# A change to a kernel

A Trainium2 kernel in Tile. Each change is traced through the code before it is run; then its result is given, and at the end why.

## The inputs

From the reference program:

~~~python
D_MODEL = 1024
BATCH = 1
SEQ = 256
DEPTH = 2
HEAD_DIM = 64
MEM_DIM = D_MODEL // 4
MEM_HEADS = MEM_DIM // HEAD_DIM
MEM_LEN = 256
FOX_DIM = D_MODEL - MEM_DIM
FOX_HEADS = FOX_DIM // HEAD_DIM
CONV_DIM = D_MODEL - MEM_DIM
CONV_WIDTH = 31
Q_BLOCK = 128
D_FF = ((8 * D_MODEL // 3 + 127) // 128) * 128
N_EXPERTS = 8
TOP_K = 2
EXPERT_FF = 7 * D_MODEL // 2
EXPERT_BLOCK = 128
N_FOX = (DEPTH + 1) // 2
N_CONV = DEPTH // 2
EPS = 1e-6
NEG_INF = -1e30
DEPTH_2 = 1
CHUNK = 64
N_DIFF_HEADS = 4
N_SB_HEADS = 8
DIFF_WIDTH = N_DIFF_HEADS * 2 * HEAD_DIM
SB_WIDTH = N_SB_HEADS * HEAD_DIM
MIX_WIDTH = DIFF_WIDTH + SB_WIDTH
IN_WIDTH = 3 * MIX_WIDTH
D_FF_2 = 4 * D_MODEL
ROPE_THETA = 10000.0
NORM_EPS = 1e-6
N_MOD = 6
_drawn_inputs = setup_inputs
def setup_inputs(seed=0):
    out = dict(first_inputs(seed))
    for name, value in second_inputs(seed + 1).items():
        if name != "x":
            out[name + "_2"] = value
    return out
def setup_inputs(seed=0):
    import zlib
    import numpy as np
    out = dict(_drawn_inputs(seed))
    spreads = {}
    factors = {'norm_mix': 3.631,
     'norm_mem': 8.0,
     'g_mq': 8.0,
     'g_mk': 8.0,
     'fox_g_q': 8.0,
     'fox_g_k': 7.895,
     'conv_b_in': 3.987,
     'conv_dw_b': 3.052,
     'conv_ln_g': 4.541,
     'conv_ln_b': 5.178,
     'ada_b_2': 3.416,
     'mix_norm_g_2': 8.0,
     'lambda_q1_2': 8.0,
     'lambda_k1_2': 8.0,
     'lambda_k2_2': 8.0,
     'diff_subln_g_2': 158.892,
     'ffn_norm_g_2': 18.603,
     'final_norm_g_2': 23.795}
    for name, (base, spread) in spreads.items():
        noise = np.random.default_rng([zlib.crc32(name.encode()), seed]).standard_normal(out[name].shape)
        drawn = base * np.exp(spread * noise) if base else spread * noise
        out[name] = __import__('jax').numpy.asarray(drawn.astype(out[name].dtype))
    for name, factor in factors.items():
        out[name] = (out[name] * factor).astype(out[name].dtype)
    return out
~~~

## The kernel

This version passes the check below. Parts that the changes do not touch are left out, as marked.

~~~python
import math
from contextlib import ExitStack
import numpy as np
import concourse.bass as bass
import concourse.tile as tile
from concourse import mybir
from concourse._compat import with_exitstack
F32 = mybir.dt.float32
F32R = mybir.dt.float32r
BF = mybir.dt.bfloat16
I32 = mybir.dt.int32
U32 = mybir.dt.uint32
# ... lines 13 to 19 left out
T = 256
# ... lines 21 to 29 left out
class Ring:
    def __init__(self, slots):
        self.slots = list(slots)
    def alloc(self, shape, dtype, name):
        pool, tag = s = self.slots.pop(0)
        self.slots.append(s)
# ... lines 36 to 44 left out
class Stream:
    def __init__(self, nc, specs, raw, hi, lo, ahead):
        self.nc, self.specs = nc, specs
        self.raw, self.hi, self.lo, self.ahead = raw, hi, lo, ahead
        self.tiles = {}
        self.units = [(i, a) for i, s in enumerate(specs) for a in range(0, s.a, s.na)]
# ... lines 51 to 56 left out
    def issue(self, n=None):
        while self.nd < (len(self.specs) if n is None else n):
# ... lines 59 to 63 left out
            s = self.specs[self.nd]
            t = self.raw.alloc([128, s.a, s.b], F32, "wraw")
            self.rowner[self.raw.last] = self.nd
            for src, c0, c1 in s.parts:
                self.nc.sync.dma_start(t[:, :, c0:c1], src)
            self.tiles[self.nd] = t
            self.nd += 1
    def prep(self):
# ... lines 72 to 74 left out
        s = self.specs[i]
        r = self.tiles[i][:, a:a + s.na, :]
        h = self.hi.alloc([128, s.na, s.b], F32R, "whi")
        l = self.lo.alloc([128, s.na, s.b], F32R, "wlo")
        nc.scalar.activation(h, r, AF.Copy)
        nc.vector.tensor_tensor(l, r, h.bitcast(F32), op=OP.subtract)
        for key in (self.hi.last, self.lo.last):
            assert self.owner.get(key, -1) < self.ndone, "unit still in use"
            self.owner[key] = self.npr
        self.pairs[self.npr] = (h, l)
        self.npr += 1
        if a + s.na >= s.a:
            del self.tiles[i]
            self.freed = i + 1
            self.issue()
    def run_ahead(self, n=None):
        lim = min(self.ndone + (self.ahead if n is None else n), len(self.units))
        while self.npr < lim and all(self.owner.get(r.slots[0], -1) < self.ndone for r in (self.hi, self.lo)):
            self.prep()
    def take(self, n):
        while self.npr < self.nt + n:
            self.prep()
        u = [self.pairs.pop(self.nt + j) for j in range(n)]
        self.nt += n
        return u
    def grow(self, pool, n):
        self.hi.add([(pool, f"h{i}") for i in range(n)])
        self.lo.add([(pool, f"l{i}") for i in range(n)])
    def shrink(self, pool):
        self.hi.drop(pool)
        self.lo.drop(pool)
    def clear_of(self, pool):
        assert all(self.owner.get((pool, t), -1) < self.ndone for t in
                   [f"{a}{i}" for a in "hl" for i in range(8)])
    def done(self, n):
        self.ndone += n
        self.run_ahead()
def two_blocks(tc, A, out, stop=None):
    nc = tc.nc
    top = ExitStack()
    const = top.enter_context(tc.tile_pool(name="const", bufs=1))
    keep = top.enter_context(tc.tile_pool(name="keep", bufs=1))
    ringA = top.enter_context(tc.tile_pool(name="ringA", bufs=1))
    hlA = top.enter_context(tc.tile_pool(name="hlA", bufs=1))
    psp = top.enter_context(tc.tile_pool(name="psp", bufs=1, space=PSUM))
    dram = top.enter_context(tc.tile_pool(name="dram", bufs=1, space=DRAM))
    top.enter_context(tc.manual_schedule())
    def bank(i, shape=(128, 512)):
        return psp.tile(list(shape), F32, name=f"b{i}", tag=f"b{i}", bufs=1)
    V, S, G, PE = nc.vector, nc.scalar, nc.gpsimd, nc.tensor
    def col(w, c0, n):
        v = w.rearrange("(k p) n -> p k n", p=128)
        if n == 512:
            return [Spec([(v[:, k:k + 4, c0:c0 + n], 0, n)], 4, n, 2) for k in (0, 4)]
        if n == 256:
            return [Spec([(v[:, :, c0:c0 + n], 0, n)], 8, n, 4)]
        return [Spec([(v[:, k:k + 4, c0:c0 + n], 0, n)], 4, n, 2) for k in (0, 4)]
    def rows(w, r0, n):
        return [Spec([(w[r:r + 256, :].rearrange("(c p) n -> p c n", p=128), 0, D)], 2, D, 1)
                for r in range(r0, r0 + n, 256)]
    def blocks(n):
# ... lines 136 to 144 stand in the diff
        return b[-1:] + b[:-1] if b[-1][1] < 512 else b
    def ffn_specs(gs, down, width):
        r, prev = [], None
        for c0, n in ffn_blocks(width):
            for g in gs:
                r += col(g, c0, n)
            if prev is not None:
                r += rows(down, *prev)
            prev = (c0, n)
        return r + rows(down, *prev)
    specs += ffn_specs((A["ffn_w_gate"][0], A["ffn_w_up"][0]), A["ffn_w_down"][0], FFN_W)
    cw = A["conv_w_in"][0]
    cv = cw.rearrange("(k p) n -> p k n", p=128)
    specs += col(A["w_mem_kv"][1], 0, 512)
    for c in range(6):
        if c == MQ_AT:
            specs += col(cw, 1536, 256)
        specs.append(Spec([(cv[:, :, c * 128:c * 128 + 128], 0, 128),
                           (cv[:, :, 768 + c * 128:768 + c * 128 + 128], 128, 256)], 8, 256, 4))
    co = A["conv_w_out"][0]
    specs += rows(co, 768, 256) + rows(co, 0, 768)
    prev = None
    for e in range(NE):
        for c0, n in blocks(EXP_W):
            specs += col(A["moe_w_gate"][0, e], c0, n) + col(A["moe_w_up"][0, e], c0, n)
            if prev is not None:
                specs += rows(*prev)
            prev = (A["moe_w_down"][0, e], c0, n)
    specs += rows(*prev)
    moe_end = len(specs)
    for c0 in (1536, 2048, 2560, 0, 512, 1024):
        specs += col(A["w_in_2"][0], c0, 512)
    specs += rows(A["w_out_2"][0], 512, 512) + rows(A["w_out_2"][0], 0, 512)
    specs += ffn_specs((A["w_ff1_2"][0],), A["w_ff2_2"][0], FF2_W)
    slotsA = [(ringA, f"r{i}") for i in range(4)]
    raw = Ring(slotsA)
    W = Stream(nc, specs, raw, Ring([(hlA, f"h{i}") for i in range(5)]),
               Ring([(hlA, f"l{i}") for i in range(5)]), 4)
    x_in = A["x"][0].rearrange("(b p) d -> b p d", p=128)
    h = keep.tile([128, 2, D], F32, name="h")
    growp = top.enter_context(tc.tile_pool(name="grow", bufs=2))
    def pool(es, name, bufs, side=None):
        return es.enter_context(tc.tile_pool(name=name, bufs=bufs, side=side, reuse_waits="tile"))
    def grow_load(ap, eng=None):
        g = growp.tile([128, D], F32, name="grow")
        (eng or nc.sync).dma_start(g, ap[None, :].to_broadcast([128, D]))
        return g
    nc.sync.dma_start(h[:, 0], x_in[0])
    gmix0 = grow_load(A["norm_mix"][0])
    W.issue(1)
    nc.sync.dma_start(h[:, 1], x_in[1])
    W.issue()
    jp = const.tile([128, 128], I32, name="jp")
    G.iota(jp, pattern=[[1, 128]], base=0, channel_multiplier=-1)
    ident = const.tile([128, 128], F32, name="ident")
    V.tensor_scalar(ident, jp, 0.0, None, op0=OP.is_equal)
    identb = const.tile([128, 128], BF, name="identb")
    V.tensor_scalar(identb, jp, 0.0, None, op0=OP.is_equal)
    causal = const.tile([128, 128], BF, name="causal")
    V.tensor_scalar(causal, jp, 0.0, NEG, op0=OP.is_gt, op1=OP.mult)
# ... lines 205 to 241 left out
    def param_columns():
        b = bank(7)
        PE.transpose(b[:, 0:NR], prm, ident[0:NR, 0:NR])
        S.activation(P, b[:, 0:NR], AF.Copy)
# ... lines 246 to 261 left out
        S.activation(dst, src, AF.Square, accum_out=ss)
# ... lines 263 to 267 left out
    def split(src, hi_, lo_):
        S.activation(hi_, src, AF.Copy)
        V.tensor_tensor(lo_, src, hi_.bitcast(F32), op=OP.subtract)
    def turn(src, n, th, tl, k0, tb, banks):
        for g in range(0, n, 4):
            m = min(4, n - g)
            b = bank(banks[(g // 4) % len(banks)])
            for j in range(m):
                PE.transpose(b[:, j * 128:j * 128 + 128], src[:, (g + j) * 128:(g + j) * 128 + 128], ident)
            v = b.rearrange("p (j t) -> p j t", t=128)[:, 0:m]
            sl = slice(tb * 128, tb * 128 + 128)
            split(v, th[:, k0 + g:k0 + g + m, sl], tl[:, k0 + g:k0 + g + m, sl])
    def mm3(o, xh, xl, wh, wl, first, last):
        PE.matmul(o, xh, wh, start=first, stop=False)
        PE.matmul(o, xl, wh, start=False, stop=False)
        PE.matmul(o, xh, wl, start=False, stop=last)
    def gemm_col(o, xt, n, tbs=(0, 1), outer=False):
        th, tl = xt
        nu = 8 // (4 if n == 256 else 2)
        na = 8 // nu
        def one(u, i, tb):
            wh, wl = u
            for kk in range(na):
                k = i * na + kk
                mm3(o[tb], th[:, k, tb * 128:tb * 128 + 128], tl[:, k, tb * 128:tb * 128 + 128],
                    wh[:, kk, :], wl[:, kk, :], k == 0, k == 7)
        if outer:
            us = W.take(nu)
            for tb in tbs:
                for i, u in enumerate(us):
                    one(u, i, tb)
                    if tb == tbs[-1]:
                        W.done(1)
                    yield
        else:
            for i in range(nu):
                u = W.take(1)[0]
                for tb in tbs:
                    one(u, i, tb)
                    if tb == tbs[-1]:
                        W.done(1)
                    yield
    def gemm_row(o, ht, chunks, first, last, outer=False, tbs=(0, 1)):
# ... lines 311 to 319 left out
        if outer:
            us = W.take(nch)
            for tb in tbs:
                for i, u in enumerate(us):
# ... lines 324 to 326 left out
                    yield
        else:
            for i in range(nch):
                u = W.take(1)[0]
                for tb in tbs:
# ... lines 332 to 334 left out
                    yield
    def run(g):
        for _ in g:
            pass
    class Bg:
        def __init__(self, g=None):
            self.g = g
        def pump(self, n=1):
            for _ in range(n):
                if self.g is None:
                    return
                try:
                    next(self.g)
                except StopIteration:
                    self.g = None
        def finish(self):
            while self.g is not None:
                self.pump()
# ... lines 353 to 355 left out
    def new_xt():
        return (xtp[0].tile([128, 8, T], F32R, name="xth"), xtp[0].tile([128, 8, T], F32R, name="xtl"))
    def norm_only(src, grow, xn=None):
        if xn is None:
            xn = scr.tile([128, D], F32, name="xn")
        row_norm(src, xn, grow)
        return xn
    def norm_turn(src, grow, xt, tb, banks):
        turn(norm_only(src, grow), 8, xt[0], xt[1], 0, tb, banks)
    def heads_stats(pss, nh):
        ss = work.tile([128, 16], F32, name="ssh")
        for i, ps in enumerate(pss):
            sq = work.tile([128, 512], F32, name="sq")
            S.activation(sq[:, 0:nh * 64], ps, AF.Square)
            V.reduce_sum(ss[:, i * nh:i * nh + nh], sq[:, 0:nh * 64].rearrange("p (h d) -> p h d", d=64),
                         axis=AX.X)
        return rstd(ss[:, 0:len(pss) * nh], len(pss) * nh, 64)
    def heads_apply(ps, r, nh, dst):
        V.tensor_tensor(dst, ps.rearrange("p (h d) -> p h d", d=64),
                        r[:, :, None].to_broadcast([128, nh, 64]), op=OP.mult)
    def run_with(g, hooks):
        i = 0
        for _ in g:
            i += 1
            if i in hooks:
                hooks[i]()
    def heads_turn(src, w, nh, gain, dst, tb, b):
        for j in range(nh):
            PE.transpose(b[0:w, j * 128:j * 128 + 128], src[:, j, 0:w], ident)
        S.activation(dst[0:w, :, tb * 128:tb * 128 + 128],
                     b[0:w].rearrange("p (j t) -> p j t", t=128)[:, 0:nh], AF.Copy, scale=gain)
    def soft_head(ap, qT, kT, vv, kd, hq, causal_mask, Lb, O, oc, vcol, rinv, ri, vw=64,
                  copy=None):
        n0 = 128 if causal_mask is not None else 256
        L = bank(Lb)
        PE.matmul(L[:, 0:n0], qT[0:kd, hq, 0:128], kT[0:kd, hq, 0:n0], start=True,
                  stop=causal_mask is None)
        if causal_mask is not None:
            PE.matmul(L[:, 0:128], identb, causal_mask, start=False, stop=True)
        PE.matmul(L[:, n0:n0 + 256], qT[0:kd, hq, 128:256], kT[0:kd, hq, 0:256], start=True,
                  stop=causal_mask is None)
        if causal_mask is not None:
            PE.matmul(L[:, n0 + 128:n0 + 256], identb, causal_mask, start=False, stop=True)
        cell = {}
        def stats():
            mx = work.tile([128, 2], F32, name="mx", bufs=3)
            V.reduce_max(mx[:, 0:1], L[:, 0:n0], axis=AX.X, negate=True)
            V.reduce_max(mx[:, 1:2], L[:, n0:n0 + 256], axis=AX.X, negate=True)
            p = cell["p"] = ap.tile([128, 512], F32, name="p", bufs=3)
            S.activation(p[:, 0:n0], L[:, 0:n0], AF.Exp, bias=mx[:, 0:1], accum_out=rinv[:, 0, ri:ri + 1])
            S.activation(p[:, n0:n0 + 256], L[:, n0:n0 + 256], AF.Exp, bias=mx[:, 1:2],
                         accum_out=rinv[:, 1, ri:ri + 1])
            return second
        def second():
            nb = n0 // 128 + 2
            b = L
            for j in range(nb):
                PE.transpose(b[:, j * 128:j * 128 + 128], cell["p"][:, j * 128:j * 128 + 128], ident)
            pT = ap.tile([128, 512], F32, name="pT")
            (copy or V.tensor_copy)(pT[:, 0:nb * 128], b[:, 0:nb * 128])
            def third():
                n = n0 // 128
# ... lines 418 to 424 stand in the diff
    def o_norm(ap, O, rinv, h0, nh, tb, w=64):
        n = nh * w
        V.reciprocal(rinv[:, tb, h0:h0 + nh], rinv[:, tb, h0:h0 + nh])
        o = ap.tile([128, 512], F32, name="on")
        V.tensor_tensor(o[:, 0:n].rearrange("p (h d) -> p h d", d=w),
                        O[tb][:, 0:n].rearrange("p (h d) -> p h d", d=w),
                        rinv[:, tb, h0:h0 + nh, None].to_broadcast([128, nh, w]), op=OP.mult)
        return o
    def mem_load(i, m):
        g = grow_load(A["norm_mem"][i])
        for tb in range(2):
            nc.sync.dma_start(m[:, tb], A["mem"][0, tb * 128:tb * 128 + 128])
        return g, [m[:, 0], m[:, 1]]
    def mem_norm(gr):
        r = []
        for m in gr[1]:
            ss = work.tile([128, 1], F32, name="ss", bufs=4)
            x = scr.tile([128, D], F32, name="xn")
            S.activation(x, m, AF.Square, accum_out=ss)
            r.append(rstd(ss, 1, D))
        for m, q in zip(gr[1], r):
            V.scalar_tensor_tensor(m, m, q, gr[0], op0=OP.mult, op1=OP.mult)
        return gr[1]
    def mem_kv(i, o, mkT, mv, ap, Tb):
        r = heads_stats([o[tb][:, 0:256] for tb in range(2)], 4)
        for tb in range(2):
            S.activation(mv[:, tb], o[tb][:, 256:512], AF.Copy)
        def apply():
            kn = [ap.tile([128, 4, 64], F32, name="kn") for tb in range(2)]
            for tb in range(2):
                heads_apply(o[tb][:, 0:256], r[:, 4 * tb:4 * tb + 4], 4, kn[tb])
            def fin():
                for tb in range(2):
                    heads_turn(kn[tb], 64, 4, pc(f"gmk{i}", n=64), mkT, tb, bank(Tb[tb]))
            return fin
        return apply
    def mq_heads(i, o, mqT, ap, Tb):
        r = heads_stats(o, 4)
        def apply():
            qn = [ap.tile([128, 4, 64], F32, name="kn") for tb in range(2)]
            for tb in range(2):
                heads_apply(o[tb], r[:, 4 * tb:4 * tb + 4], 4, qn[tb])
            def fin():
                for tb in range(2):
                    heads_turn(qn[tb], 64, 4, gsc[0:64, 1 + i:2 + i], mqT, tb, bank(Tb[tb]))
            return fin
        return apply
    def pipeline(jobs, lag, after={}):
# ... lines 473 to 491 stand in the diff
    ap = pool(ph, "att", 2)
    a1 = pool(ph, "att1", 1)
    u0 = new_xt()
# ... lines 495 to 502 stand in the diff
    mqT = a1.tile([64, 4, T], F32, name="mqT")
    mkT = a1.tile([64, 4, T], F32, name="mkT")
    mv = a1.tile([128, 2, 256], F32, name="mv")
    dwr = [ap.tile([128, 512], F32, name="p", bufs=3) for i in range(2)]
    for i in range(2):
        nc.sync.dma_start(dwr[i][0:31, 0:384], A["conv_dw"][0, :, i * 384:i * 384 + 384])
    cs = a1.tile([128, 2, 12], F32, name="cs")
    ncs = a1.tile([128, 2, 12], F32, name="ncs")
    rinv = op_.tile([128, 2, 16], F32, name="rinv", bufs=1)
    lf = a1.tile([128, 2, 12], F32, name="lf")
    lt = a1.tile([128, 2, 12], F32, name="lt")
    o = [bank(4), bank(5)]
    g = gemm_col([o[0][:, 0:268], o[1][:, 0:268]], u0, 268, outer=True)
    for i in range(4):
        next(g)
    turn(xn1, 8, u0[0], u0[1], 0, 1, [2, 3])
    run(g)
    for tb in range(2):
        V.tensor_tensor(lf[:, tb], o[tb][:, 0:12], bfx, op=OP.add)
    st_ = {}
    st_["mq"] = mq_heads(0, [o[tb][:, 12:268] for tb in range(2)], mqT, ap, (6, 7))
    V.scalar_tensor_tensor(lt, lf, -1.0, lf, op0=OP.mult, op1=OP.max)
    S.activation(lt, lt, AF.Exp, scale=-1.0)
    S.activation(lt, lt, AF.Ln, bias=onec)
    def forget():
        V.scalar_tensor_tensor(lf, lf, 0.0, lt, op0=OP.min, op1=OP.subtract)
# ... lines 529 to 548 stand in the diff
        qas = []
        for tb in range(2):
            qa = ap.tile([128, 8, 66], F32, name="qa")
            G.memset(qa[:, :, 64:66], 1.0)
            if qh[1]:
                G.tensor_copy(qa[:, 0:qh[1], 65], cs[:, tb, qh[0]:qh[0] + qh[1]])
            if kh[1]:
                G.tensor_copy(qa[:, qh[1]:nh, 64], ncs[:, tb, kh[0]:kh[0] + kh[1]])
            qas.append(qa)
# ... lines 558 to 568 stand in the diff
                        heads_turn(qa[:, g:g + 4], 66, 4, P[0:66, R["fgk"]:R["fgk"] + 1],
                                   kT[:, kh[0] + g - qh[1]:kh[0] + g - qh[1] + 4], tb, b)
# ... lines 571 to 577 stand in the diff
    o = [bank(2), bank(3)]
    def turn_mem0(tb):
        turn(mx_[tb], 8, mT[0], mT[1], 0, tb, [4, 5])
    run_with(gemm_col(o, u0, 512), {4: ap_, 6: lambda: turn_mem0(0), 8: fin})
    ap_, fin = qk_block(o, (0, 0), (4, 8))
    OO = {}
# ... lines 584 to 610 stand in the diff
    bg = Bg(bg0())
    bg.pump(3)
    turn_mem0(1)
    ap_()
    bg.pump(2)
    def O_of(half):
        if half not in OO:
# ... lines 618 to 649 stand in the diff
                            acc[tb][n], op=OP.add)
    def out_proj(xt, order, add, norm, turned, acc, bks, more=0):
        es = ExitStack()
        if more:
            hlB = pool(es, "hlB", 1, "right")
            W.grow(hlB, more)
        g = gemm_row(acc, xt, order, False, True, outer=True)
        for i in range(len(order)):
            next(g)
        if more:
            W.shrink(hlB)
        add(acc, 0)
        x0 = norm(0)
        for i in range(min(5, len(order))):
            next(g)
        turned(x0, 0, bks[0:2])
        run(g)
        if more:
            W.clear_of(hlB)
        es.close()
        add(acc, 1)
        x1 = norm(1)
        return lambda: turned(x1, 1, bks[2:4])
    def dump():
        for tb in range(2):
            nc.sync.dma_start(out[0, tb * 128:tb * 128 + 128], h[:, tb])
        lv.close()
        top.close()
# ... lines 678 to 685 stand in the diff
                  lambda x, tb, bk: turn(x, 8, z0[0], z0[1], 0, tb, bk), acc0, (2, 3, 4, 5))
    po.close()
    if stop == "fox":
        t1()
        return dump()
    def ffn(xt, width, gated, t1, finish, tick=lambda: None, free=lambda b: None, near_end=lambda: None):
        with ExitStack() as es:
            fp = pool(es, "ffn", 2)
            acc = [[bank(4), bank(5)], [bank(6), bank(7)]]
            prev = None
            rot = 0
            bl = ffn_blocks(width)
            def ticked(g):
                for _ in g:
                    tick()
            for fi, (c0, n) in enumerate(bl):
                gv = [bank(rot)[:, 0:n], bank(rot + 1)[:, 0:n]]
                g = gemm_col(gv, xt, n, outer=fi == 0)
                if fi == 0:
                    for i in range(2 if n == 256 else 4):
                        next(g)
                    t1()
                ticked(g)
                hn = [fp.tile([128, 512], F32, name=f"sg{tb}") for tb in range(2)]
                for tb in range(2):
                    S.activation(hn[tb][:, 0:n], gv[tb], AF.Silu if gated else AF.Relu)
                if gated:
                    r2 = (rot + 2) % 4
                    gv = [bank(r2)[:, 0:n], bank(r2 + 1)[:, 0:n]]
                    ticked(gemm_col(gv, xt, n))
                for tb in range(2):
                    V.tensor_tensor(hn[tb][:, 0:n], gv[tb], hn[tb][:, 0:n], op=OP.mult)
                free(rot if gated else 2)
                if prev is not None:
                    ticked(gemm_row(acc, prev[0], list(range(prev[1] // 128)), prev[2], False))
                ht = (fp.tile([128, 4, T], F32R, name="hth"), fp.tile([128, 4, T], F32R, name="htl"))
                for tb in range(2):
                    turn(hn[tb], n // 128, ht[0], ht[1], 0, tb, [(rot if gated else 2) + tb])
                prev = (ht, n, fi == 0)
                rot = (rot + 2) % 4 if gated else 0
            near_end()
            g = gemm_row(acc, prev[0], list(range(prev[1] // 128)), False, True, outer=True)
            for i in range(prev[1] // 128):
                next(g)
            finish(acc, 0)
            run(g)
            finish(acc, 1)
    colsA = const.tile([128, 48], F32, name="colsA")
    ad = ExitStack()
    adp = pool(ad, "ada", 2)
    cs2 = adp.tile([128, 8], F32, name="cs2", bufs=1)
    S.activation(cs2, P[:, R["c"]:R["c"] + 8], AF.Silu)
    av = A["ada_w_2"][0].rearrange("(k p) n -> p k n", p=128)
    ada_t, ada_acc = {}, {}
    ada_done = [0]
    def ada_load(i):
        if i < 24:
            t = adp.tile([128, 4, 512], F32, name="adw")
            nc.sync.dma_start(t, av[:, (i % 2) * 4:(i % 2) * 4 + 4, (i // 2) * 512:(i // 2) * 512 + 512])
            ada_t[i] = t
    def ada():
        for j in range(12):
            m = adp.tile([128, 512], F32, name="adm", bufs=3)
            for k in range(8):
                t = ada_t[2 * j + k // 4][:, k % 4]
                if k == 0:
                    S.activation(m, t, AF.Copy, scale=cs2[:, 0:1])
# ... lines 753 to 759 left out
                yield
    def ada_sum(bk):
# ... lines 762 to 765 left out
        for j in js:
            m = ada_acc.pop(j)
# ... lines 768 to 774 left out
    u1 = new_xt()
# ... lines 776 to 781 left out
    def adtick():
        nt_[0] += 1
        for _ in range(2 if nt_[0] % 8 == 0 else 1):
            if len(ada_acc) < 3:
                adg.pump(1)
# ... lines 787 to 789 left out
    def adfree(bk):
        ada_sum(bk)
        left[0] -= 1
        if left[0] == 0:
# ... lines 794 to 802 left out
            S.activation(gr, b[0:8, 0:256].rearrange("p (a b) -> p a b", a=2), AF.Copy)
            for i in range(2):
                nc.sync.dma_start(gd[8 * i:8 * i + 8], gr[:, i])
    def turn_mem():
        nonlocal gmix1
        m1_["t"] = new_xt()
        for tb in range(2):
            turn(m1_["x"][tb], 8, m1_["t"][0], m1_["t"][1], 0, tb, [2 * tb, 2 * tb + 1])
# ... lines 811 to 813 left out
    if stop == "ffn":
        for tb in range(2):
            turn(xs[tb], 8, u1[0], u1[1], 0, tb, [0, 1])
# ... lines 817 to 820 left out
    mkT = cp.tile([64, 4, T], F32, name="mkT")
    mqT = cp.tile([64, 4, T], F32, name="mqT")
    mv = cp.tile([128, 2, 256], F32, name="mv")
    rinv = cp.tile([128, 2, 4], F32, name="rinv")
    om = [bank(4), bank(5)]
    run_with(gemm_col(om, m1_["t"], 512), {3: lambda: turn(xs[0], 8, u1[0], u1[1], 0, 0, [2, 3])})
    turn(xs[1], 8, u1[0], u1[1], 0, 1, [2, 3])
# ... lines 828 to 832 left out
    def diagonals(c):
        diag[c] = []
        for w in range(PT[c]):
            d = ap.tile([128, 128], F32, name="dh", bufs=33)
            S.activation(d, ident, AF.Copy, scale=dwc[:, c, w:w + 1])
            diag[c].append(d)
            yield
    def pe_taps(c):
        b = tapb
        for w, d in enumerate(diag.pop(c)):
            if w % 4 == 3:
                yield
            PE.matmul(b[:, c % 2 * T:c % 2 * T + T], d, uT[:, c, w:w + T], start=w == 0, stop=w == PT[c] - 1)
        return b
    def dve_taps(c):
        v2 = ap.tile([128, T], F32, name="v2")
        for w in range(PT[c], 31):
# ... lines 850 to 857 left out
            yield
        V.tensor_tensor(vT[:, c], vT[:, c], v2, op=OP.add)
    mix = new_xt()
    ob4 = bank(4)
    O = [ob4[:, 0:256], ob4[:, 256:512]]
    jobs = [(lambda i=i: soft_head(ap, mqT, mkT, mv, 64, i, None, 5 + i % 3, O, i * 64, i * 64, rinv, i,
                                   copy=lambda o, x: S.activation(o, x, AF.Copy)))
# ... lines 865 to 867 left out
    def conv_in(c, tick):
        b = bank(1 + c % 2)
        us = W.take(2)
        for half in range(2):
            cc = slice(half * 128, half * 128 + 128)
            ob = b[:, half * T:half * T + T]
            for i, (wh, wl) in enumerate(us):
                for kk in range(4):
                    k = i * 4 + kk
                    PE.matmul(ob, wh[:, kk, cc], th[:, k], start=k == 0, stop=False)
                    PE.matmul(ob, wh[:, kk, cc], tl[:, k], start=False, stop=False)
                    PE.matmul(ob, wl[:, kk, cc], th[:, k], start=False, stop=k == 7)
# ... lines 880 to 888 left out
    conv_in(0, lambda: dg.pump(3))
    later = mem_kv(1, om, mkT, mv, ap, (7, 4))
    for c in range(6):
# ... lines 892 to 895 left out
        def tick():
            dg.pump(3)
            dt.pump(3)
            heads.pump(1)
        if c + 1 == MQ_AT:
            o = [bank(5), bank(6)]
            for _ in gemm_col([o[0][:, 0:256], o[1][:, 0:256]], u1, 256):
                dt.pump(2)
        if c < 5:
            conv_in(c + 1, tick)
        if c + 1 == MQ_AT:
            later()
            later = mq_heads(1, [o[tb][:, 0:256] for tb in range(2)], mqT, ap, (7, 0))
# ... lines 909 to 911 left out
        if c == MQ_AT:
            later()
            mean = bank(0)
            heads = Bg(pipeline(jobs, 2))
        for _ in pe_taps(c):
            heads.pump(1)
            dt.pump(2)
# ... lines 919 to 923 left out
        if c == 4:
            heads.finish()
            on = []
            for tb in range(2):
                on.append(o_norm(ap, O, rinv, 0, 4, tb))
                dt.pump(3)
            for tb in range(2):
                turn(on[tb], 2, mix[0], mix[1], 6, tb, [5 + tb])
# ... lines 932 to 935 left out
    og.pump(2)
    PE.matmul(mean[:, 0:T], ones, vT[:, 5], start=False, stop=True)
    og.pump(1)
# ... lines 939 to 951 left out
    for tb in range(2):
# ... lines 953 to 968 left out
    zT = new_xt()
# ... lines 970 to 979 left out
    out_proj(mix, [0, 1, 2, 3, 4, 5], residual, lambda tb: norm_only(h[:, tb], gffn1, zN[:, tb]),
             lambda x, tb, bk: turn(x, 8, zT[0], zT[1], 0, tb, bk), accc, (0, 1, 2, 3), 3)()
# ... lines 982 to 994 left out
    for tb in range(2):
# ... lines 996 to 999 left out
    for tb in range(2):
# ... lines 1001 to 1008 left out
    for tb in range(2):
        V.tensor_scalar(sel[:, tb], iota[:, 0:8], mxf[:, tb, 0:1], None, op0=OP.is_equal)
        V.tensor_scalar(oh2[:, tb], iota[:, 0:8], mxf[:, tb, 1:2], None, op0=OP.is_equal)
    for tb in range(2):
# ... lines 1013 to 1025 left out
    if NC:
        ringC = pool(rb, "ringC", 1, "right")
        W.raw.add([(ringC, f"r{i}") for i in range(NC)])
        W.until_pool.append(ringC)
        W.issue()
    def gather(e, base):
        xe = (mp.tile([128, 8, 128], F32R, name="xeh"), mp.tile([128, 8, 128], F32R, name="xel"))
        p = mp.tile([128, 2, 128], F32, name="oneh")
        for tb in range(2):
# ... lines 1035 to 1044 left out
        for tb in range(2):
            PE.transpose(b[:, tb * 128:tb * 128 + 128], p[:, tb], ident)
        pt = mp.tile([128, 256], F32, name="ptok")
        S.activation(pt, b[:, 0:256], AF.Copy)
        return xe, pt
    def combine(e, acc, pt):
        y = scr.tile([128, D], F32, name="xn")
        for n in range(2):
            S.activation(y[:, n * 512:n * 512 + 512], acc[n], AF.Copy)
        i = 0
        for tb in range(2):
# ... lines 1056 to 1061 left out
    def overflow():
        cnt = m1.tile([128, 8], F32, name="cnt")
        b = bank(0)
        for tb in range(2):
# ... lines 1066 to 1075 left out
        with tc.If(most > 128):
            for e in range(NE):
                xe, pt = gather(e, 128)
                acc = [bank(4), bank(5)]
                for fi, (c0, n) in enumerate(blocks(EXP_W)):
                    gu = []
                    for gi, nm in enumerate(("moe_w_gate", "moe_w_up")):
                        ob = bank(gi)
                        v = A[nm][0, e].rearrange("(k p) n -> p k n", p=128)
                        for k in range(0, 8, 2):
                            w = wt2()
                            nc.sync.dma_start(w, v[:, k:k + 2, c0:c0 + n])
                            for kk in range(2):
                                for part in range(2):
                                    PE.matmul(ob, xe[part][:, k + kk].bitcast(F32), w[:, kk],
                                              start=k + kk + part == 0, stop=k + kk + part == 8)
                        gu.append(ob)
# ... lines 1093 to 1096 left out
                    turn(sg, 4, ht[0], ht[1], 0, 0, [2])
                    for c in range(4):
                        w = wt2()
                        nc.sync.dma_start(w, A["moe_w_down"][0, e, c0 + c * 128:c0 + c * 128 + 128].rearrange(
# ... lines 1101 to 1111 left out
    for e in range(NE):
        xe = xes[e][0]
        for fi, (c0, n) in enumerate(bl):
            rot = 2 * ((e * len(bl) + fi) % 2)
            gb, ub = bank(rot), bank(rot + 1)
            run(gemm_col([gb], xe, n, tbs=(0,)))
            sg = mp.tile([128, 512], F32, name="sg")
            S.activation(sg, gb, AF.Silu)
            run(gemm_col([ub], xe, n, tbs=(0,)))
            V.tensor_tensor(sg, ub, sg, op=OP.mult)
            if prev is not None:
                pe_, pacc, pht, pfi = prev
                run(gemm_row([pacc], pht, list(range(4)), pfi == 0, pfi == len(bl) - 1, tbs=(0,)))
                if pfi == len(bl) - 1:
                    combine(pe_, pacc, xes.pop(pe_)[1])
# ... lines 1127 to 1129 left out
            turn(sg, 4, ht[0], ht[1], 0, 0, [rot])
# ... lines 1131 to 1134 left out
    run(gemm_row([pacc], pht, list(range(4)), False, True, tbs=(0,)))
    combine(pe_, pacc, xes.pop(pe_)[1])
# ... lines 1137 to 1142 left out
    for i, nm in enumerate(("mixg", "ffng")):
# ... lines 1144 to 1167 left out
    u2 = new_xt()
    xn0 = mod_norm(0)
    xn1 = mod_norm(1)
    mod_turn(0, xn0, u2, 0, [0, 1])
# ... lines 1172 to 1175 left out
    for i, nm in enumerate(("lambda_q1_2", "lambda_k1_2", "lambda_q2_2", "lambda_k2_2")):
# ... lines 1177 to 1202 left out
    def plain(o, tb, dst, scale):
        q = ap.tile([128, 512], F32, name="nat")
        S.activation(q, o, AF.Copy, scale=scale)
        def fin(bks):
            for g in range(2):
                heads_turn(q.rearrange("p (h d) -> p h d", d=64)[:, g * 4:g * 4 + 4], 64, 4, 1.0,
                           dst[:, g * 4:g * 4 + 4], tb, bank(bks[g]))
        return fin
    o = [bank(4), bank(5)]
    g = gemm_col(o, u2, 512, outer=True)
    for i in range(4):
        next(g)
    mod_turn(0, xn1, u2, 1, [2, 3])
    run(g)
    lq = [plain(o[tb], tb, sqT, 0.125) for tb in range(2)]
    o = [bank(2), bank(3)]
    run_with(gemm_col(o, u2, 512), {3: lambda: lq[0]([6, 7]), 5: lambda: lq[1]([6, 7])})
    lk = [plain(o[tb], tb, skT, 1.0) for tb in range(2)]
    o = [bank(0), bank(1)]
    run_with(gemm_col(o, u2, 512), {3: lambda: lk[0]([6, 7]), 5: lambda: lk[1]([6, 7])})
    for tb in range(2):
        S.activation(sv[:, tb], o[tb], AF.Copy)
    def rotate(i, ob):
        for tb in range(2):
            pv = ob[tb].rearrange("p (h d) -> p h d", d=64)
# ... lines 1228 to 1235 left out
            yield
    def turn_diff(i, dst, bk):
        for tb in range(2):
            for g in range(2):
                heads_turn(dqk[i][:, tb].rearrange("p (h d) -> p h d", d=64)[:, g * 4:g * 4 + 4], 64, 4,
                           0.125 if i == 0 else 1.0, dst[:, g * 4:g * 4 + 4], tb, bank(bk[g]))
                yield
    dT = [None, None]
    def bg2():
        obq = [bank(6), bank(7)]
        yield from gemm_col(obq, u2, 512)
        ob = [bank(0), bank(1)]
        g = gemm_col(ob, u2, 512)
        next(g)
        yield
        r = rotate(0, obq)
        for _ in range(2):
            next(g)
            next(r)
            yield
        yield from g
        yield
        yield from rotate(1, ob)
        for i, nm in enumerate(("qa", "ka")):
            dT[i] = sp_.tile([64, 8, T], F32, name=nm, bufs=1)
            yield from turn_diff(i, dT[i], (0, 1))
    bg = Bg(bg2())
    mix2 = new_xt()
    O = []
    for g in range(2):
        Z, A1 = [], []
        for i in range(4):
# ... lines 1268 to 1274 left out
            Z.append(z)
            bg.pump(1)
# ... lines 1277 to 1279 left out
            A1.append(t)
        SPt = []
        for i in range(4):
# ... lines 1283 to 1285 left out
            SPt.append(s_)
            bg.pump(1)
        for i in range(4):
# ... lines 1289 to 1292 left out
            bg.pump(1)
            S.activation(A1[i], z[:, 0:384], AF.Exp)
        if g == 0:
            O = [bank(6), bank(7)]
        for i in range(4):
            hh = 4 * g + i
            c = slice(hh * 64, hh * 64 + 64)
            PE.matmul(O[0][:, c], A1[i][:, 0:128], sv[:, 0, c], start=True, stop=True)
            PE.matmul(O[1][:, c], A1[i][:, 128:256], sv[:, 0, c], start=True, stop=False)
            PE.matmul(O[1][:, c], A1[i][:, 256:384], sv[:, 1, c], start=False, stop=True)
    bg.finish()
    os_ = [ap.tile([128, 512], F32, name="on") for tb in range(2)]
    for tb in range(2):
        S.activation(os_[tb], O[tb], AF.Copy)
    acc2 = [[], []]
    sbg = []
    def bg3():
        ob = [bank(0), bank(1)]
        yield from gemm_col(ob, u2, 512)
        yield
        for tb in range(2):
            S.activation(dv[:, tb], ob[tb], AF.Copy)
            yield
        acc2[0] = [bank(0), bank(1)]
        g = gemm_row(acc2, mix2, [4, 5, 6, 7], True, False, outer=True)
        sbg.append(g)
        for _ in range(4):
            next(g)
            yield
    bg = Bg(bg3())
    O2 = []
    def diff_job(hh):
        ps_, Ls = [], []
        def first():
            for m in range(2):
# ... lines 1328 to 1333 left out
                Ls.append(L)
        def stats():
            sm = work.tile([128, 2, 2], F32, name="sm2", bufs=3)
            for m in range(2):
# ... lines 1338 to 1344 left out
                ps_.append(p)
# ... lines 1346 to 1368 left out
    for i in range(6):
        if i < 4:
            dj[i][0]()
            bg.pump(1)
            sms[i] = dj[i][1]()
        if i == 0:
            for tb in range(2):
                bg.pump(1)
                turn(os_[tb], 4, mix2[0], mix2[1], 4, tb, [6 + tb])
            O2 += [bank(6), bank(7)]
        bg.pump(1)
        if 0 <= i - 1 < 4:
            dj[i - 1][2](sms[i - 1])
            bg.pump(1)
            wts[i - 1] = dj[i - 1][3]()
            bg.pump(1)
        if 0 <= i - 2 < 4:
            dj[i - 2][4](wts[i - 2])
            bg.pump(1)
    bg.finish()
    acc2[1] = [bank(2), bank(3)]
    od = []
    for tb in range(2):
# ... lines 1392 to 1395 left out
        od.append(rstd(ss[:, 0:4], 4, 128))
    for tb in range(2):
        o_ = ap.tile([128, 512], F32, name="on")
        ov = o_.rearrange("p (h d) -> p h d", d=128)
        V.tensor_tensor(ov, O2[tb].rearrange("p (h d) -> p h d", d=128),
                        od[tb][:, :, None].to_broadcast([128, 4, 128]), op=OP.mult)
        V.tensor_tensor(ov, ov, subg[:, None, :].to_broadcast([128, 4, 128]), op=OP.mult)
        od[tb] = o_
    run(sbg[0])
    for tb in range(2):
        turn(od[tb], 4, mix2[0], mix2[1], 0, tb, [4 + tb])
# ... lines 1407 to 1428 left out
    f2 = new_xt()
# ... lines 1430 to 1452 left out
_INS = ['x', 'mem', 'norm_mix', 'norm_mem', 'norm_ffn', 'w_mem_kv', 'g_mq', 'g_mk', 'fox_w_in', 'fox_b_f',
# ... lines 1454 to 1458 left out
def kernel(**inputs):
# ... lines 1460 to 1462 left out
    from concourse import mybir as _mybir
    from concourse.bass_utils import run_bass_kernel_spmd as _run
# ... lines 1465 to 1476 left out
~~~

## The check

Each version is built for the chip and then run in the instruction-level simulator with its race detector on. The run must end, and the outputs must be finite and agree with the reference within bounds. A version can fail by a data race, a semaphore race, a deadlock, NaN or inf, wrong values, a read of memory that it has not written, or a refusal by the build. The simulator fills memory that was never written with NaN and refuses most reads of bytes that still belong to an earlier tile. Tile gives a tile its slot at its first write; tiles of one tag take their slots in the order in which the code first writes them, while other ready work may be reordered; a deadlock over slots is found when the kernel is built. The race detector takes semaphore waits and drains, with what follows from them, as order. Queue order serves between TensorE's matmuls and transposes, except in the row-tile case below; on another engine it does not order a compute instruction's write after an earlier compute instruction's read, whatever the distance. It also counts as data races, when nothing orders them, two engines on one PSUM bank and 32-partition quadrant, reads included; two matmuls from different row tiles of one tiling mode into one bank and quadrant; and two Pool instructions in which different Q7 cores both read or both write the same 16 partitions, the cores being counted from each operand's start partition. A wait on an engine's compute instruction covers its earlier compute instructions. Most reads of SBUF or PSUM bytes last written under another tensor's name are refused, padding included.

## Change 1, to the kernel above

~~~diff
--- before.py
+++ after.py
@@ -136,9 +136,9 @@
         return [(c, min(512, n - c)) for c in range(0, n, 512)]
     specs = []
     fw = A["fox_w_in"][0]
-    for c0, n in ((2304, 268), (0, 512), (512, 512), (1024, 512), (1536, 512), (2048, 256)):
+    for c0, n in ((2304, 268), (0, 512), (512, 512), (1024, 512), (1536, 512)):
         specs += col(fw, c0, n)
-    specs += col(A["w_mem_kv"][0], 0, 512)
+    specs += col(A["w_mem_kv"][0], 0, 512) + col(fw, 2048, 256)
     specs += rows(A["fox_w_out"][0], 0, D)
     def ffn_blocks(width):
         b = blocks(width)
@@ -418,7 +418,7 @@
                 for tb, js in ((0, range(n)), (1, range(n, n + 2))):
                     js = list(js)
                     for i, j in enumerate(js):
-                        PE.matmul(O[tb][:, oc:oc + vw], pT[:, j * 128:j * 128 + 128],
+                        PE.matmul((O() if callable(O) else O)[tb][:, oc:oc + vw], pT[:, j * 128:j * 128 + 128],
                                   vv[:, j - js[0], vcol:vcol + vw], start=i == 0, stop=i == len(js) - 1)
             return third
         return stats
@@ -473,19 +473,19 @@
         q2, q3 = [], []
         n = len(jobs)
         for i in range(n + lag + 1):
+            if 0 <= i - lag < n:
+                q3.append(q2.pop(0)())
+            if 0 <= i - lag - 1 < n:
+                q3.pop(0)()
+                if i - lag - 1 in after:
+                    after[i - lag - 1]()
             if i < n:
                 st = jobs[i]()
                 yield
                 q2.append(st())
+            else:
                 yield
-            if 0 <= i - lag < n:
-                q3.append(q2.pop(0)())
-                yield
-            if 0 <= i - lag - 1 < n:
-                q3.pop(0)()
-                if i - lag - 1 in after:
-                    after[i - lag - 1]()
-                yield
+            yield
     po = ExitStack()
     op_ = pool(po, "atto", 2)
     ph = ExitStack()
@@ -495,8 +495,8 @@
     mld = mem_load(0, a1.tile([128, 2, D], F32, name="memn"))
     xn0 = norm_only(h[:, 0], gmix0)
     W.run_ahead(2)
+    turn(xn0, 8, u0[0], u0[1], 0, 0, [0, 1])
     xn1 = norm_only(h[:, 1], gmix0)
-    turn(xn0, 8, u0[0], u0[1], 0, 0, [0, 1])
     qT = a1.tile([66, 12, T], F32, name="qT")
     kT = a1.tile([66, 12, T], F32, name="kT")
     vN = a1.tile([128, 2, 768], F32, name="vN")
@@ -529,20 +529,20 @@
         st_["mq"] = st_["mq"]()
     def columns():
         param_columns()
-        b = bank(5)
+        b = bank(6)
         for c in range(6):
             PE.transpose(b[:, c * 32:c * 32 + 31], dwr[c // 3][0:31, c % 3 * 128:c % 3 * 128 + 128],
                          ident[0:31, 0:31])
         S.activation(dwc, b[:, 0:192].rearrange("p (c w) -> p c w", w=32)[:, :, 0:31], AF.Copy)
     def cumulate():
-        cb = bank(4)
+        cb = bank(7)
         PE.matmul(cb[:, 0:12], utri, lf[:, 0], start=True, stop=True)
         PE.matmul(cb[:, 12:24], ones, lf[:, 0], start=True, stop=False)
         PE.matmul(cb[:, 12:24], utri, lf[:, 1], start=False, stop=True)
         V.tensor_copy(cs, cb[:, 0:24].rearrange("p (b h) -> p b h", b=2))
         V.tensor_scalar(ncs, cs, -1.0, None, op0=OP.mult)
     o = [bank(2), bank(3)]
-    run_with(gemm_col(o, u0, 512), {2: forget, 3: columns, 7: cumulate})
+    run_with(gemm_col(o, u0, 512), {2: forget, 7: cumulate})
     def qk_block(o, qh, kh):
         nh = qh[1] + kh[1]
         r = heads_stats(o, 8)
@@ -558,11 +558,11 @@
         def apply():
             for tb in range(2):
                 heads_apply(o[tb], r[:, 8 * tb:8 * tb + 8], 8, qas[tb][:, :, 0:64])
-        def fin():
+        def fin(bks=(6, 7)):
             for tb in range(2):
                 qa = qas[tb]
                 for g in range(0, nh, 4):
-                    b = bank(6 + (g // 4) % 2)
+                    b = bank(bks[(g // 4) % 2])
                     if g < qh[1]:
                         heads_turn(qa[:, g:g + 4], 66, 4, gsc[0:66, 0:1], qT[:, qh[0] + g:qh[0] + g + 4], tb, b)
                     else:
@@ -571,7 +571,7 @@
         return apply, fin
     ap_, fin = qk_block(o, (0, 8), (0, 0))
     o = [bank(0), bank(1)]
-    run_with(gemm_col(o, u0, 512), {1: lambda: st_["mq"](), 4: ap_, 8: fin})
+    run_with(gemm_col(o, u0, 512), {1: columns, 3: lambda: st_["mq"](), 4: ap_, 8: fin})
     ap_, fin = qk_block(o, (8, 4), (0, 4))
     mx_ = mem_norm(mld)
     mT = new_xt()
@@ -584,27 +584,32 @@
     oT = []
     acc0 = [[], []]
     def bg0():
+        ov, om = [bank(0), bank(1)], [bank(6), bank(7)]
+        yield from gemm_col(ov, u0, 512)
+        g = gemm_col(om, mT, 512)
+        next(g)
+        yield
+        for tb in range(2):
+            S.activation(vN[:, tb, 0:512], ov[tb], AF.Copy)
+        yield from g
         ob = [bank(0), bank(1)]
-        yield from gemm_col(ob, u0, 512)
-        for tb in range(2):
-            S.activation(vN[:, tb, 0:512], ob[tb], AF.Copy)
-        obs = [bank(6)[:, 0:256], bank(7)[:, 0:256]]
-        yield from gemm_col(obs, u0, 256)
+        ov = [ob[0][:, 0:256], ob[1][:, 0:256]]
+        g = gemm_col(ov, u0, 256)
+        next(g)
         yield
-        for tb in range(2):
-            S.activation(vN[:, tb, 512:768], obs[tb], AF.Copy)
-        ob = [bank(0), bank(1)]
-        yield from gemm_col(ob, mT, 512)
+        f = mem_kv(0, om, mkT, mv, ap, (6, 7))
+        next(g)
         yield
-        f = mem_kv(0, ob, mkT, mv, ap, (6, 7))
-        yield
+        next(g)
         f = f()
         yield
+        run(g)
         yield
+        for tb in range(2):
+            S.activation(vN[:, tb, 512:768], ov[tb], AF.Copy)
         f()
-        while len(oT) < 3:
+        while not oT:
             yield
-        yield
         acc0[0] += [bank(0), bank(1)]
         acc0[1] += [bank(6), bank(7)]
         yield from gemm_row(acc0, oT[0], [0, 1, 2, 3], True, False, outer=True)
@@ -618,32 +623,33 @@
             OO[half] = [bank(4), bank(5)]
         return OO[half]
     def fox_job(i):
-        return lambda: soft_head(ap, qT, kT, vN, 66, i, causal, 2 + i % 2, O_of(i // 8), (i % 8) * 64,
+        return lambda: soft_head(ap, qT, kT, vN, 66, i, causal, 2 + i % 2, lambda: O_of(i // 8), (i % 8) * 64,
                                  i * 64, rinv, i)
     def mem_job(i):
-        return lambda: soft_head(ap, mqT, mkT, mv, 64, i, None, 2 + i % 2, O_of(1), (4 + i) * 64,
+        return lambda: soft_head(ap, mqT, mkT, mv, 64, i, None, 2 + i % 2, lambda: O_of(1), (4 + i) * 64,
                                  i * 64, rinv, 12 + i)
     jobs = [fox_job(i) for i in range(12)] + [mem_job(i) for i in range(4)]
     j1 = jobs[1]
     def with_turns():
         x = j1()
-        fin()
+        fin((4, 5))
         return x
     jobs[1] = with_turns
     on = {}
     def half0():
         for tb in range(2):
             on[tb] = o_norm(op_, OO[0], rinv, 0, 8, tb)
-    def half0_turn(tb):
-        if tb == 0:
-            oT.append(new_xt())
-        turn(on[tb], 4, oT[0][0], oT[0][1], 0, tb, [6 + tb])
-        oT.append(tb)
-    for i, _ in enumerate(pipeline(jobs, 1, {7: half0, 9: lambda: half0_turn(0), 10: lambda: half0_turn(1)})):
-        if i % 4 in (0, 2):
+    def half0_turn():
+        oT.append(new_xt())
+        for tb in range(2):
+            turn(on[tb], 4, oT[0][0], oT[0][1], 0, tb, [6 + tb])
+    for i, _ in enumerate(pipeline(jobs, 1, {7: half0, 8: half0_turn})):
+        if i % 2 == 0 or i // 2 % 5 in (0, 2, 4):
             bg.pump(1)
+    oT = oT[0]
+    for tb in range(2):
+        on[tb] = o_norm(op_, OO[1], rinv, 8, 8, tb)
     bg.finish()
-    oT = oT[0]
     def residual(acc, tb):
         for n in range(2):
             V.tensor_tensor(h[:, tb, n * 512:n * 512 + 512], h[:, tb, n * 512:n * 512 + 512],
@@ -678,8 +684,6 @@
     ph.close()
     z0 = new_xt()
     gffn0 = grow_load(A["norm_ffn"][0])
-    for tb in range(2):
-        on[tb] = o_norm(op_, OO[1], rinv, 8, 8, tb)
     for tb in range(2):
         turn(on[tb], 4, oT[0], oT[1], 4, tb, [2 + tb])
     t1 = out_proj(oT, [4, 5, 6, 7], residual, lambda tb: norm_only(h[:, tb], gffn0),
~~~

### Trace

1. The hunks, in order.
- `specs`: the 256 columns at 2048 of `fox_w_in` move behind `w_mem_kv[0]`.
- `third`: `O` may be a callable, so banks 4 and 5 are allocated at the first output matmul.
- `pipeline`: each trip now runs `second`, `third` and the hook first, then the new job, with two yields per trip.
- `turn(xn0, ...)` moves ahead of the norm of `xn1`.
- `columns` moves from bank 5 to 6 and `cumulate` from bank 4 to 7; `columns` leaves its hook.
- `fin` takes a bank pair.
- `columns` becomes hook 1 of the next gemm, and the `mq` turn becomes hook 3.
- `bg0` is rewritten: `ov` on banks 0 and 1, `om` on 6 and 7, the `vN` copies move, and the loop waits on `not oT`.
- The jobs pass lambdas; `fin((4, 5))`; `half0_turn` is merged at hook 8; the pump rule is new; the second `o_norm` moves ahead of `bg.finish()`.
- The old second `o_norm` is removed.

2. Does the weight stream still match its consumers? `bg0` takes `gemm_col(ov, u0, 512)`, `gemm_col(om, mT, 512)`, `gemm_col(ov, u0, 256)`, then `gemm_row`. The specs give 1536/512, `w_mem_kv`, 2048/256, then `fox_w_out` rows. Units are 4, 4, 2 on both sides, so they agree.

3. Early banks. Banks 4 and 5 hold the first `o`, last read by `heads_apply` in `forget` (hook 2). `cumulate` writes bank 7 at hook 7 and copies it to `cs`. In the next gemm, hook 1 runs `param_columns` on bank 7 and the tap transposes on bank 6. Hook 3 runs the `mq` turn on 6 and 7, and hook 8 runs `fin` on 6 and 7. Each tile's reader is written before the next allocation. `P` is written at hook 1, ahead of `gsc` at hook 3. The lines that form `gsc` are left out. Nothing printed between the old and new place of `columns` reads `P`.

4. What each pump of `bg0` does. A 512-wide `gemm_col` has `nu = 8 // 2 = 4` units and two `tb`, so 8 yields; a 256-wide one has 4.
- Pumps 1 to 8: the `ov` gemm.
- Pump 9: that gemm ends, `next(g)` on `om`, `yield`.
- Pump 10: `S.activation(vN[:, tb, 0:512], ov[tb], AF.Copy)`, then yield 2 of `om`.
- Pumps 11 to 16: yields 3 to 8 of `om`.
- Pump 17: first step of the 256 gemm.
- Pump 18: `mem_kv` statistics and the `mv` copy.
- Pump 19: `apply`.
- Pump 20: `run(g)`.
- Pump 21: `vN[:, tb, 512:768]`, then `f()`, which writes `mkT`.
- Pump 22 onward: `gemm_row` once `oT` is filled.

The first write of `vN` is therefore pump 10. In the old `bg0` it was pump 9.

5. When the pumps happen. `bg.pump(3)` and `bg.pump(2)` give 5 before the loop. Trip t yields indices 2t and 2t+1. The even index always pumps, and the odd one pumps when `t % 5` is 0, 2 or 4. Totals at the end of each trip: t0 7, t1 8, t2 10, t3 11, t4 13, t5 15, t6 16, t7 18, t8 19, t9 21, t10 23.

6. Is `vN` written before the first `third`? With `lag = 1`:
- Trip 0: job 0 scores, yield 0 (pump 6), stats, yield 1 (pump 7).
- Trip 1: `second` of job 0; `i - lag - 1 = -1`, so no `third`; job 1 and `fin((4, 5))`; yield 2 (pump 8); stats; yield 3, where `3 // 2 % 5 = 1` gives no pump.
- Trip 2 begins with `second` of job 1 and then `q3.pop(0)()`, the `third` of job 0, with no yield in front of it.

That `third` issues `PE.matmul(..., vv[:, j - js[0], vcol:vcol + vw], ...)` with `vv = vN` and `vcol = 0`. It reads `vN[:, 0, 0:64]` for `tb` 0, and `vN[:, 0, 0:64]` and `vN[:, 1, 0:64]` for `tb` 1. Eight pumps have run. The copy comes at pump 10, at yield 5, the end of trip 2. The two activations in `bg0` are the only printed writers of `vN`.

7. Cross-check against the old version, to test the count. Old trip 0 yielded indices 0 and 1, trip 1 yielded 2, 3, 4, and trip 2 yielded 5, 6, 7 before its `third`. The rule `i % 4 in (0, 2)` pumped at 0, 2, 4, 6, which are pumps 6, 7, 8, 9. Pump 9 held the copy, so the old order fitted with no margin. The new version has one pump fewer before the read and needs one more. Dependencies follow the traced order, so the matmul gets no wait on the copy; the copy is traced as a write after that read. Head 0 reads bytes of `vN` that the kernel has not written.

8. The later `vN` reads. The `third` of job j runs at the start of trip j+2. Job 1 runs at trip 3 with 10 pumps done, so columns 64:128 exist. Job 8 needs columns 512:576 at trip 10, and pump 21 falls at yield 19 in trip 9. `mkT` is needed from trip 12 and `mv` from trip 14. Only job 0 is early.

9. Could a slot cycle stop the build first?
- Banks 4 and 5: `fin((4, 5))` at trip 1, `O_of(0)` at trip 2, `half0` after the `third` of job 7 at trip 9, `O_of(1)` at trip 10. Each holder is read out before the next one writes.
- Banks 6 and 7: `om` is written from pump 9 and last read at pump 19, the `mem_kv` turn is at pump 21, `half0_turn` is at the start of trip 10, and `acc0[1]` is allocated at pump 22.
- Banks 0 and 1: `ov` is copied at pump 10, rewritten at 17, copied at 21, then `acc0[0]` follows.
- `oT`: the depth of `xtp` is left out; the last reads of `mT` (pump 16) and `u0` (pump 20) precede its first write.
- Banks 2 and 3: job i writes at trip i, after `second` of job i-2 at trip i-1.
- `pT` has two slots: `second` of job j+1 reuses the slot of job j-1, whose `third` ran a trip earlier.

No cycle appears in the printed lines.

10. Remaining places. The tag `on` has two slots, and the second `o_norm` follows both turns of trip 10 and the last `third` at trip 17. `rinv[:, :, 8:16]` is complete after the stats of trip 15. The conv pipeline with `lag = 2` rotates banks 5, 6, 7 and three `p` slots. Job 3 reuses bank 5 at trip 3, after `second` of job 0 at trip 2, and `heads.finish()` drains the rest. The code around it is partly left out.

11. Weighing. One fault is found, and it is certain on every schedule because it lies in the traced order: the output matmuls of head 0 read `vN[:, :, 0:64]` two pumps before its first write. Any NaN in bank 4 and in the output would follow from that read and come later. How the builder treats a read of a tile that has no slot yet is not stated, so a refusal at build time remains a lesser possibility. The forecast is a failure by a read of unwritten memory.

Verdict before the run: it reads memory that it has not written, or goes out of bounds (chance of passing: 3 in 100).

### Result

The version read memory that it had not written, or went out of bounds.

~~~text
RuntimeError: Attempt to read data for sbuf tensor vN_192 (id: 43) accessed memory that's uninitialized
~~~

## Trying a fix

Step 6 already found this fault: `vN_192` in the message is `vN`, read by the `third` of job 0 after 8 pumps, while its first copy is pump 10. Two pumps are owed before trip 2; adding them ahead of the loop keeps the new `pipeline` order whole.

~~~diff
--- before.py
+++ after.py
@@ -618,5 +618,5 @@
     turn_mem0(1)
     ap_()
-    bg.pump(2)
+    bg.pump(4)
     def O_of(half):
         if half not in OO:
~~~

Seven pumps now precede the loop, so pump 10, with the copy, falls at yield 2 in trip 1, ahead of the first `third`. The `om` gemm starts at pump 9, after both `turn_mem0` calls. Pump 21 moves to trip 8; pump 24, in trip 10 after `half0_turn`, is the first to find `oT` filled. Banks keep their order of holders. The remaining risk is a second fault in left-out lines that the stop at the uninitialized read hid. Chance of passing: 86 in 100.

The patched version passed the check.

The run confirms that two more pumps before the loop let the kernel pass; it was not run on a chip. The patch cures the fault by tracing the copy before the read, so the matmul now waits for the copy. It gives up two steps of interleaving: two `ov` gemm steps move ahead of job 0's scores. Pump 10 is the last before that `third`, so no pump is spare.

## Why change 1 failed

The code and step 7 decide this case: dependencies follow traced order, so a read traced before a tile's first write gets no wait on it, and the later write cannot supply its data. The old `pipeline` traced yields 5 and 6 ahead of that `third`, and pump 9 at yield 6 held the copy. On a chip head 0 would multiply stale SBUF bytes, so the output would be wrong (not run).

The trace in hindsight. Step 6 decided it, on the pump table of step 4 and the totals of step 5. The result settles the doubt of step 11: the build accepted the early read, and the simulator refused it at run time. That the build completed also closes the slot-cycle question of step 9. Steps 3, 9 and 10 rested partly on left-out lines: the forming of `gsc`, the depth of `xtp`, and the code around the conv pipeline. The trace named no second fault, and the patched version passed without another repair.

To carry over. When a change alters the yields of interleaved generators or the rule that pumps them, count the pumps up to the write of the bytes that each job reads, and check that this write is traced before that read.
